# A change to a kernel

A Trainium2 kernel in raw Bass. Each change is traced through the code before it is run; then its result is given, and at the end why.

## The inputs

From the reference program:

~~~python
D_MODEL = 1024
BATCH = 1
SEQ = 256
DEPTH = 2
DEC_BATCH = 8
DEC_SEQ = 1
PAST_LEN = 2048
PAGE_SIZE = 128
LRU_WIDTH = D_MODEL
LRU_HEADS = 16
LRU_BLOCK = LRU_WIDTH // LRU_HEADS
CONV_A_WIDTH = 4
LRU_C = 8.0
SC_WIDTH = D_MODEL
CONV_B_WIDTH = 3
PLE_DIM = 256
D_FF = 3 * D_MODEL
N_EXPERTS = 8
TOP_K = 2
D_FF_EXPERT = 3 * D_MODEL // 2
N_DENSE = (DEPTH + 1) // 2
N_MOE = DEPTH // 2
EPS = 1e-6
IN_COLS = 2 * LRU_WIDTH + 3 * SC_WIDTH + 2 * D_MODEL
SPLIT_IDX = (LRU_WIDTH, 2 * LRU_WIDTH, 2 * LRU_WIDTH + SC_WIDTH,
             2 * LRU_WIDTH + 2 * SC_WIDTH, 2 * LRU_WIDTH + 3 * SC_WIDTH,
             2 * LRU_WIDTH + 3 * SC_WIDTH + D_MODEL)
kernel_name = "hawk_shortconv_parallel_hybrid_step"
~~~

The reference program's inputs, by name, type and shape:

~~~text
x_prompt: float32 [1, 256, 1024]
x_sample: float32 [8, 1, 1024]
state_lru_h: float32 [2, 8, 1024]
state_conv_a: float32 [2, 8, 3, 1024]
state_conv_b: float32 [2, 8, 2, 1024]
p_prompt: float32 [2, 1, 256, 256]
p_sample: float32 [2, 8, 1, 256]
norm_mix: float32 [2, 1024]
w_in: float32 [2, 1024, 7168]
conv_a_w: float32 [2, 4, 1024]
conv_a_b: float32 [2, 1024]
lru_wx: float32 [2, 16, 64, 64]
lru_bx: float32 [2, 1024]
lru_wa: float32 [2, 16, 64, 64]
lru_ba: float32 [2, 1024]
lru_lambda: float32 [2, 1024]
w_a_out: float32 [2, 1024, 1024]
conv_b_w: float32 [2, 3, 1024]
w_b_out: float32 [2, 1024, 1024]
w_o: float32 [2, 1024, 1024]
norm_ffn: float32 [2, 1024]
ffn_w_gu: float32 [1, 1024, 6144]
ffn_w_dn: float32 [1, 3072, 1024]
router: float32 [1, 1024, 8]
moe_w_gu: float32 [1, 8, 1024, 3072]
moe_w_dn: float32 [1, 8, 1536, 1024]
norm_ple: float32 [2, 1024]
w_ple_gate: float32 [2, 1024, 1024]
w_ple_proj: float32 [2, 256, 1024]
final_norm: float32 [1024]
~~~

## The kernel

This version passes the check below. Parts that the changes do not touch are left out, as marked.

~~~python
import math
from contextlib import ExitStack
import concourse.bass as bass
from concourse import mybir
F32 = mybir.dt.float32
F16 = mybir.dt.float16
ALU = mybir.AluOpType
ACT = mybir.ActivationFunctionType
AX = mybir.AxisListType
P = 128
SEQ, NSAMP, D, LAYERS = 256, 8, 1024, 2
T = SEQ + NSAMP
C = D // P
HEADS, HB = 16, 64
PLE, PC = 256, 2
FF, FE, NE = 3072, 1536, 8
EPS = 1e-6
WS, XS = 256.0, 16.0
UNSCALE = 1.0 / (WS * XS)
SLOTS = 4
# ... lines 21 to 27 stand in the diff
N_MIX = [0, MIX_U + (FFN_IT + 3) * SEC + SEC]
N_GU = N_MIX[0] + MIX_U
# ... lines 30 to 35 stand in the diff
A_EXT = 3 + T + 24
B_EXT = 2 + T + 16
def row_table():
    at, out = 0, {}
    for name, n in (("norm_mix", 2), ("conv_a_w", 8), ("conv_a_b", 2), ("lru_bx", 2), ("lru_ba", 2),
                    ("lru_lambda", 2), ("conv_b_w", 6), ("norm_ffn", 2), ("norm_ple", 2), ("final_norm", 1),
                    ("state_lru_h", 16), ("state_conv_a", 48), ("state_conv_b", 32)):
        out[name] = (at, n)
        at += n
# ... lines 45 to 51 stand in the diff
        def sb(name, shape, dt=F32):
            return ctx.enter_context(nc.sbuf_tensor(name, shape, dt))
        def sem(name):
            return ctx.enter_context(nc.semaphore(name))
        raw = sb("raw", [P, SLOTS, UNIT])
        wh = sb("wh", [P, SLOTS, UNIT], F16)
        wl = sb("wl", [P, SLOTS, UNIT], F16)
        h = sb("h", [P, C, T])
        xa = sb("xa", [P, C, A_EXT])
        ub = sb("ub", [P, C, B_EXT])
        ya = sb("ya", [P, C, T])
# ... lines 63 to 66 left out
        xn = sb("xn", [P, 2, C, T], F16)
        ga = sb("ga", [P, 2, C, T], F16)
        gb = sb("gb", [P, 2, C, T], F16)
# ... lines 70 to 72 left out
        ot = sb("ot", [P, 2, 2, T])
        var = sb("var", [P, T])
        std = sb("std", [P, T])
        rstd = sb("rstd", [P, T])
        rtmp = sb("rtmp", [P, T])
        ident = sb("ident", [P, P])
        ones = sb("ones", [P, P])
# ... lines 80 to 89 left out
        smq = sb("smq", [P, C, NSAMP])
        st = sb("st", [P, C, 30])
# ... lines 92 to 97 stand in the diff
        top = sb("top", [P, 3])
        den = sb("den", [P, 3])
        pr = sb("pr", [P, 3, NE])
# ... lines 101 to 105 left out
        hid = w1[:].rearrange("p a c t -> p (a c t)").bitcast(F16).rearrange("p (s c t) -> p s c t", s=2, c=24)
        w1_flat = w1[:].rearrange("p a c t -> p (a c t)")
        vrows = w1_flat[:, 0:D]
# ... lines 109 to 116 stand in the diff
        pair_u, pair_w = pair2[:, 0], pair2[:, 1]
        plew = side[:].rearrange("p a c n -> p (a c n)").rearrange("p (k n) -> p k n", k=PC)
        acc = ctx.enter_context(nc.psum_tensor("acc", [P, 4, 512], F32))
        aux = ctx.enter_context(nc.psum_tensor("aux", [P, 4, 512], F32))
        w_loaded = [sem(f"w_loaded{i}") for i in range(SLOTS)]
        hi_done, lo_done = sem("hi_done"), sem("lo_done")
        unit_mm = sem("unit_mm")
        evac_done = sem("evac_done")
        aux_full, aux_done = sem("aux_full"), sem("aux_done")
        ot_free, pair_free = sem("ot_free"), sem("pair_free")
        dv = sem("dv")
        vec_step, act_step = sem("vec_step"), sem("act_step")
        const_ready = sem("const_ready")
        small_loaded, x_loaded, p_loaded = sem("small_loaded"), sem("x_loaded"), sem("p_loaded")
        side_loaded = sem("side_loaded")
        sq_ready = sem("sq_ready")
        nf_ready, nh_ready, xn_ready = sem("nf_ready"), sem("nh_ready"), sem("xn_ready")
        ua_ready = sem("ua_ready")
# ... lines 135 to 144 stand in the diff
        AX_NORM, AX_GATES, AX_STATES, AX_PLE = [], [], [], []
        at = AX_P
        for l in range(LAYERS):
# ... lines 148 to 150 left out
            AX_NORM.append(AX_STATES[-1] + 1)
# ... lines 152 to 158 stand in the diff
        AX_NORM.append(at + 1)
# ... lines 160 to 162 left out
        def _(sp):
# ... lines 164 to 166 left out
            def load(n, src, slot, k, it=None, step=0):
                cols = src.shape[-1]
                if it is not None:
                    sp.wait_ge(hi_done, it * step + (n - LEAD))
                    sp.wait_ge(lo_done, it * step + (n - LEAD))
                elif n >= SLOTS:
                    sp.wait_ge(hi_done, n - LEAD)
                    sp.wait_ge(lo_done, n - LEAD)
                dst = raw[:, slot, 0:k * cols].rearrange("p (c m) -> p c m", c=k)
                sp.dma_start(dst, src).then_inc(w_loaded[slot], 16)
# ... lines 177 to 209 left out
            dn = a["moe_w_dn"][0].rearrange("e (c p) m -> p e c m", p=P)
            with sp.Fori(0, NE) as e:
                for u in range(MOE_GU):
                    col = (u % 2) * FE + (u // 2) * 256
# ... lines 214 to 221 stand in the diff
            sp.dma_start(o["y_prompt"][0, P:2 * P, :], yrows[:, 1, :]).then_inc(y_out, 16)
            sp.dma_start(o["y_sample"][:, 0, :], yrows[0:NSAMP, 2, :]).then_inc(y_out, 16)
            sp.wait_ge(y_out, 48)
        @block.gpsimd
        def _(pool):
            nc.gpsimd.memset(side[:], 0.0).then_inc(const_ready, 1)
            nc.gpsimd.memset(ident[:], 0.0).then_inc(const_ready, 1)
            nc.gpsimd.memset(ones[:], 1.0).then_inc(const_ready, 1)
            nc.gpsimd.memset(eps[:], EPS).then_inc(const_ready, 1)
            nc.gpsimd.memset(tiny[:], 1e-30).then_inc(const_ready, 1)
            nc.gpsimd.memset(xa[:, :, 0:3], 0.0).then_inc(const_ready, 1)
# ... lines 233 to 243 stand in the diff
                    for k in range(2):
                        at = k * HB
                        pool.dma_start(side[at:at + HB, g, :, at:at + HB], heads[k]).then_inc(side_loaded, 16)
# ... lines 247 to 250 left out
            for l in range(LAYERS):
# ... lines 252 to 254 left out
                for dst, r, n in ((o["conv_a_prompt"][l, 0], 0, 3), (o["conv_a_sample"][l, :, 2, :], 3, NSAMP),
                                  (o["conv_b_prompt"][l, 0], 11, 2), (o["conv_b_sample"][l, :, 1, :], 13, NSAMP),
                                  (o["lru_h_prompt"][l], 21, 1), (o["lru_h_sample"][l], 22, NSAMP)):
                    pool.dma_start(dst, rows[r:r + n, :]).then_inc(rows_out, 16)
# ... lines 259 to 266 stand in the diff
        def _(pe):
            ax = [0]
            def aux_bank():
                i = ax[0]
                ax[0] += 1
                if i >= 4:
                    pe.wait_ge(aux_done, i - 3)
                return aux[:, i % 4, :]
            def unit(n, slot, half, x, k_chunks, cols, x0=0, at=None, it=None, step=0):
                extra = 0 if it is None else it * step
                if it is not None:
                    pe.wait_ge(evac_done, extra + (n - 1))
                    pe.wait_ge(hi_done, extra + (n + 1))
# ... lines 280 to 286 stand in the diff
                tl = wl[:, slot, 0:k_chunks * cols].rearrange("p (c m) -> p c m", c=k_chunks)
                for m in range(cols // P):
                    bank = acc[:, 2 * half + m, 0:T]
# ... lines 290 to 306 left out
            def norm_stats():
                k = norms[0]
                norms[0] += 1
                bank = aux_bank()
                for c in range(C):
                    if c % 2 == 0:
# ... lines 313 to 319 stand in the diff
                for c in range(4):
                    last = nc.tensor.transpose(bank[:, c * P:c * P + N_ROWS], vrows[0:N_ROWS, (4 * g + c) * P:(4 * g + c + 1) * P],
                                               ident[0:N_ROWS, 0:N_ROWS])
                last.then_inc(aux_full, 1)
# ... lines 324 to 375 left out
            ple(0, N_PLE[0])
            mixer(1)
# ... lines 378 to 403 stand in the diff
            for t, (lo, n) in enumerate(((0, P), (P, P), (SEQ, NSAMP))):
                for g in range(2):
                    bank = aux_bank()
# ... lines 407 to 410 left out
        def _(act):
# ... lines 412 to 429 left out
            def aux_bank():
                i = ax[0]
                ax[0] += 1
                act.wait_ge(aux_full, i + 1)
                return aux[:, i % 4, :]
            def hi(n, size=UNIT, it=None, step=0, slot=None):
                s = n % SLOTS if slot is None else slot
                extra = 0 if it is None else it * step
                turn = 16 * (n // SLOTS + 1)
                act.wait_ge(w_loaded[s], turn if it is None else it * (16 * step // SLOTS) + turn)
                if n >= SLOTS:
                    act.wait_ge(unit_mm, (n - LEAD) if it is None else extra + (n - LEAD))
                nc.scalar.activation(wh[:, s, 0:size], raw[:, s, 0:size], ACT.Copy, scale=WS).then_inc(hi_done, 1)
            def psum_ready(n, it=None, step=0):
                act.wait_ge(unit_mm, n + 1 if it is None else it * step + (n + 1))
                return acc[:, 2 * (n % 2):2 * (n % 2) + 2, 0:T]
# ... lines 446 to 462 left out
            def evac(n, dst, func=ACT.Copy, scale=UNSCALE):
                nc.scalar.activation(dst, psum_ready(n), func, scale=scale).then_inc(evac_done, 1)
            def evac_ot(n):
                if ots[0] >= 2:
# ... lines 467 to 473 stand in the diff
                nc.scalar.activation(vec[:, 4 * g:4 * g + 4, 0:N_ROWS],
                                     aux_bank().rearrange("p (c r) -> p c r", c=4)[:, :, 0:N_ROWS],
                                     ACT.Copy).then_inc(aux_done, 1)
# ... lines 477 to 552 left out
            def gate_up(n, u, p, it, step, pairs):
                src = psum_ready(n, it, step)
                s = p % 2
                if u % 2 == 0:
                    act.wait_ge(pair_free, it * pairs + (prs[0] + p + 1))
                    nc.scalar.activation(pair_g[:, s], src, ACT.Copy, scale=UNSCALE)
                    nc.scalar.activation(pair_t[:, s], src, ACT.Tanh, scale=0.5 * UNSCALE).then_inc(evac_done, 1)
                else:
                    nc.scalar.activation(pair_u[:, s], src, ACT.Copy, scale=UNSCALE).then_inc(evac_done, 1)
# ... lines 562 to 573 left out
                    evac_ot(n)
            ple(0, N_PLE[0])
# ... lines 576 to 601 stand in the diff
                for g in range(2):
                    nc.scalar.activation(yrows[0:n, t, g * 512:(g + 1) * 512], aux_bank()[0:n, :],
                                         ACT.Copy).then_inc(aux_done, 1)
        @block.vector
        def _(vec_e):
# ... lines 607 to 610 left out
            def op(ins, s=dv, by=1):
                count[s] = count.get(s, 0) + by
                ins.then_inc(s, by)
                prev[0] = s
            def settle():
                s = prev[0]
                vec_e.wait_ge(s, count[s] if loop[0] is None else loop[0] * loop[1][s] + count[s])
            def lo(n, size=UNIT, it=None, step=0):
                s = n % SLOTS
                vec_e.wait_ge(hi_done, n + 1 if it is None else it * step + (n + 1))
# ... lines 621 to 627 stand in the diff
                vec_e.wait_ge(act_step, act_seen[0])
# ... lines 629 to 632 left out
            def square(i):
                op(V.tensor_tensor(sq[:, 2 * i:2 * i + 2, :], h[:, 2 * i:2 * i + 2, :], h[:, 2 * i:2 * i + 2, :],
                                   ALU.mult), sq_ready)
# ... lines 636 to 856 left out
            def ple(l, n):
                norm(v("norm_ple", l))
                vec_e.wait_ge(aux_done, AX_PLE[l])
                for u in range(SEC):
# ... lines 861 to 868 left out
                    op(V.scalar_tensor_tensor(out=h[:, s, :], in0=ya[:, s, :], scalar=0.5, in1=h[:, s, :],
# ... lines 870 to 889 stand in the diff
                    loop[:] = [it, rates]
                    body(it)
                loop[:] = [None, {}]
                for s, rate in rates.items():
                    assert count[s] - before.get(s, 0) == rate
                    count[s] += rate * (turns - 1)
# ... lines 896 to 905 left out
            for k in range(3):
                for u in range(SEC):
# ... lines 908 to 911 left out
                    if k == 2:
                        square(u)
# ... lines 914 to 919 stand in the diff
            op(V.tensor_tensor(pr[:], lg[:], top[:].unsqueeze(2).to_broadcast([P, 3, NE]), ALU.subtract), vec_step)
            for t in range(3):
# ... lines 922 to 928 left out
                op(V.tensor_tensor(cmp_a[:], cmp_a[:], cmp_b[:], ALU.add))
# ... lines 930 to 936 stand in the diff
            settle()
            op(V.tensor_reduce(den[:], pr[:], AX.X, ALU.add))
            settle()
            op(V.reciprocal(den[:], den[:]))
# ... lines 941 to 967 stand in the diff
        "w_in", "conv_a_w", "conv_a_b", "lru_wx", "lru_bx", "lru_wa", "lru_ba", "lru_lambda", "w_a_out", "conv_b_w",
        "w_b_out", "w_o", "norm_ffn", "ffn_w_gu", "ffn_w_dn", "router", "moe_w_gu", "moe_w_dn", "norm_ple",
# ... lines 970 to 989 left out
~~~

## The check

Each version is built for the chip and then run in the instruction-level simulator with its race detector on. The run must end, and the outputs must be finite and agree with the reference within bounds. A version can fail by a data race, a semaphore race, a deadlock, NaN or inf, wrong values, a read of memory that it has not written, or a refusal by the build. The simulator fills memory that was never written with NaN and refuses most reads of bytes that still belong to an earlier tile. The race detector takes semaphore waits and drains, with what follows from them, as order. Queue order serves between TensorE's matmuls and transposes, except in the row-tile case below; on another engine it does not order a compute instruction's write after an earlier compute instruction's read, whatever the distance. It also counts as data races, when nothing orders them, two engines on one PSUM bank and 32-partition quadrant, reads included; two matmuls from different row tiles of one tiling mode into one bank and quadrant; and two Pool instructions in which different Q7 cores both read or both write the same 16 partitions, the cores being counted from each operand's start partition. A wait on an engine's compute instruction covers its earlier compute instructions. Most reads of SBUF or PSUM bytes last written under another tensor's name are refused, padding included.

## Change 1, to the kernel above

~~~diff
--- before.py
+++ after.py
@@ -21,7 +21,12 @@
 UNIT = 2048
 LEAD = SLOTS - 1
 SEC = 4
-FFN_IT, MOE_GU, MOE_DN = FF // 512, 2 * FE // 256, D // P
+FFN_IT, MOE_GU, MOE_DN = FF // 512, 2 * FE // 256, 8
+EC = FE // P
+DN_K = EC // 4
+CAP = 96
+SPILLS = -(-T // CAP) - 1
+TOK = ((0, P), (P, P), (SEQ, NSAMP))
 MOE_U = MOE_GU + MOE_DN
 IN_SECTIONS = 7
 MIX_U = (IN_SECTIONS + 3) * SEC
@@ -30,6 +35,8 @@
 N_DN = N_GU + FFN_IT * SEC
 N_MOE = N_MIX[1] + MIX_U
 N_PLE = [N_DN + 3 * SEC, N_MOE + NE * MOE_U]
+MOE_EVAC = MOE_GU + 2
+UNCOUNTED = NE * (MOE_U - MOE_EVAC)
 N_END = N_PLE[1] + SEC
 IN_RUNS = [(1, 2, 1), (3, 1, 4), (4, 1, 3), (5, 2, 5)]
 GELU_C = math.sqrt(2.0 / math.pi)
@@ -45,7 +52,7 @@
     return out, at
 ROWS, N_ROWS = row_table()
 def moe_unit_size(u):
-    return UNIT if u % MOE_U < MOE_GU else 12 * P
+    return UNIT if u % MOE_U < MOE_GU else DN_K * 512
 def program(nc, a, o):
     ctx = ExitStack()
     with ctx:
@@ -92,6 +99,17 @@
         rows = sb("rows", [32, D])
         rt = sb("rt", [P, C, NE])
         lg = sb("lg", [P, 3, NE])
+        prs = sb("prs", [P, 3, NE + 1, 2], F16)
+        prs_e = sb("prs_e", [P, 3, 2], F16)
+        iota = sb("iota", [P, CAP])
+        slot_id = sb("slot_id", [P, 1])
+        pos = sb("pos", [P, 3, NE + 1])
+        over = sb("over", [NE, 1])
+        flag = sb("flag", [1, 1], mybir.dt.int32)
+        spare = sb("spare", [1, 1])
+        csr = sb("csr", [P, 2])
+        csl = sb("csl", [P, 1])
+        identh = sb("identh", [P, P], F16)
         cmp_a = sb("cmp_a", [P, NE, NE])
         cmp_b = sb("cmp_b", [P, NE, NE])
         rank = sb("rank", [P, 3, NE])
@@ -109,8 +127,23 @@
         xrows = w1_flat[:, D:D + 3 * D].rearrange("p (t n) -> p t n", t=3)
         prows = w1_flat[:, 4 * D:4 * D + 3 * LAYERS * PLE].rearrange("p (l t n) -> p l t n", l=LAYERS, t=3)
         yrows = w1_flat[:, 0:3 * D].rearrange("p (t n) -> p t n", t=3)
-        cx = w1_flat[:, 0:3 * NE * P].rearrange("p (t e n) -> p t e n", t=3, e=NE)
-        cb = ya
+        w1_half = w1_flat.bitcast(F16)
+        hid_e = w1_half[:, 0:2 * EC * CAP].rearrange("p (s c t) -> p s c t", s=2, c=EC)
+        at = 2 * EC * CAP
+        nt = w1_half[:, at:at + 6 * D].rearrange("p (s t n) -> p s t n", s=2, t=3)
+        at = (at + 6 * D) // 2
+        sel_f = w1_flat[:, at:at + T]
+        xg = ga[:].rearrange("p a c t -> p (a c t)")[:, 0:2 * C * CAP].rearrange("p (s c t) -> p s c t", s=2, c=C)
+        sel = ga[:].rearrange("p a c t -> p (a c t)")[:, 2 * C * CAP:2 * C * CAP + 3 * CAP].rearrange("p (t n) -> p t n", t=3)
+        ye = gb[:].rearrange("p a c t -> p (a c t)")[:, 0:2 * D].rearrange("p (s n) -> p s n", s=2)
+        sel_t = gb[:].rearrange("p a c t -> p (a c t)")[:, 2 * D:2 * D + T]
+        mask_t, cum = var[0:NE, :], rtmp[0:NE, :]
+        pb = ya
+        ow = xa[:].rearrange("p c t -> p (c t)")[:, 0:UNIT]
+        ub_flat = ub[:].rearrange("p c t -> p (c t)")
+        xg_f = ub_flat[:, 0:C * CAP].rearrange("p (c t) -> p c t", c=C)
+        hid_f = ub_flat[:, C * CAP:(C + EC) * CAP].rearrange("p (c t) -> p c t", c=EC)
+        y_f = ub_flat[:, (C + EC) * CAP:(C + EC) * CAP + P]
         pair = sa[:].rearrange("p (k s c) t -> p k s c t", k=2, s=2)
         pair_g, pair_t = pair[:, 0], pair[:, 1]
         pair2 = sg[:].rearrange("p (k s c) t -> p k s c t", k=2, s=2)
@@ -135,10 +168,20 @@
         ga_ready, gb_ready, xm_ready = sem("ga_ready"), sem("gb_ready"), sem("xm_ready")
         st_ready, rows_out = sem("st_ready"), sem("rows_out")
         hid_ready = sem("hid_ready")
-        cx_ready = sem("cx_ready")
+        mask_ready, pos_ready = sem("mask_ready"), sem("pos_ready")
+        sel_ready, selt_ready = sem("sel_ready"), sem("selt_ready")
+        gat_full, gat_done = sem("gat_full"), sem("gat_done")
+        sc_full, sc_done = sem("sc_full"), sem("sc_done")
+        csl_ready = sem("csl_ready")
+        ys_ready = sem("ys_ready")
+        sp_sel, sp_gat, sp_x, sp_csl = sem("sp_sel"), sem("sp_gat"), sem("sp_x"), sem("sp_csl")
+        sp_w, sp_used = sem("sp_w"), sem("sp_used")
+        sp_mm, sp_gu, sp_hid = sem("sp_mm"), sem("sp_gu"), sem("sp_hid")
+        sp_ye, sp_sc, sp_h, sp_pass = sem("sp_ye"), sem("sp_sc"), sem("sp_h"), sem("sp_pass")
         y_out, old_out = sem("y_out"), sem("old_out")
         def v(name, layer=0, k=0):
             return ROWS[name][0] + layer + k
+        N_CONST = 14 + NE
         AX_VEC = 2
         AX_H = AX_VEC + C
         AX_P = AX_H + LAYERS * PC
@@ -152,7 +195,10 @@
             at = AX_NORM[-1]
             if l == 1:
                 AX_LOGITS = at + 1
-                AX_CB = at = AX_LOGITS + NE
+                AX_NT = AX_LOGITS + 6
+                AX_MASK = AX_NT + 1
+                AX_POS = AX_MASK + 1
+                AX_PB = at = AX_POS + NE
             AX_NORM.append(at + 1)
             AX_PLE.append(AX_NORM[-1] + C)
             at = AX_PLE[-1]
@@ -214,8 +260,9 @@
                     load(n0 + u, gu[:, bass.ds(e, 1), :, col:col + 256].rearrange("p e c m -> p (e c) m"),
                          u % SLOTS, C, e, MOE_U)
                 for u in range(MOE_DN):
-                    load(n0 + MOE_GU + u, dn[:, bass.ds(e, 1), :, u * P:(u + 1) * P].rearrange("p e c m -> p (e c) m"),
-                         u % SLOTS, FE // P, e, MOE_U)
+                    half, k = u // 4, u % 4 * DN_K
+                    src = dn[:, bass.ds(e, 1), k:k + DN_K, half * 512:(half + 1) * 512]
+                    load(n0 + MOE_GU + u, src.rearrange("p e c m -> p (e c) m"), u % SLOTS, DN_K, e, MOE_U)
             matrix(a["w_ple_gate"][1], N_PLE[1])
             sp.wait_ge(aux_done, AX_OUT + 6)
             sp.dma_start(o["y_prompt"][0, 0:P, :], yrows[:, 0, :]).then_inc(y_out, 16)
@@ -233,11 +280,19 @@
             nc.gpsimd.memset(ub[:, :, 0:2], 0.0).then_inc(const_ready, 1)
             nc.gpsimd.memset(tri[:], 0.0).then_inc(const_ready, 1)
             nc.gpsimd.memset(lg[:], 0.0).then_inc(const_ready, 1)
-            pool.wait_ge(const_ready, 9)
+            nc.gpsimd.memset(pos[:], -1.0).then_inc(const_ready, 1)
+            nc.gpsimd.memset(prs[:], 0.0).then_inc(const_ready, 1)
+            nc.gpsimd.iota(iota[:], pattern=[[1, CAP]], base=0, channel_multiplier=0,
+                           allow_small_or_imprecise_dtypes=True).then_inc(const_ready, 1)
+            nc.gpsimd.iota(slot_id[:], pattern=[[0, 1]], base=0, channel_multiplier=1,
+                           allow_small_or_imprecise_dtypes=True).then_inc(const_ready, 1)
+            pool.wait_ge(const_ready, 13)
             nc.gpsimd.affine_select(out=ident[:], in_=ident[:], compare_op=ALU.not_equal, fill=1.0, base=0,
                                     pattern=[[-1, P]], channel_multiplier=1).then_inc(const_ready, 1)
             for e in range(1, NE):
                 nc.gpsimd.memset(tri[:, e, 0:e], 1.0).then_inc(const_ready, 1)
+            pool.wait_ge(const_ready, 14)
+            nc.gpsimd.tensor_copy(identh[:], ident[:]).then_inc(const_ready, 1)
             def side_gates(l):
                 for g, w in enumerate((a["lru_wx"], a["lru_wa"])):
                     heads = w[l].rearrange("(c two) i j -> two i c j", two=2)
@@ -259,8 +314,31 @@
                 if l + 1 < LAYERS:
                     pool.wait_ge(aux_full, AX_PLE[l])
                     nc.gpsimd.memset(side[:], 0.0).then_inc(const_ready, 1)
-                    pool.wait_ge(const_ready, 18)
+                    pool.wait_ge(const_ready, N_CONST + 1)
                     side_gates(l + 1)
+            pool.wait_ge(aux_done, AX_POS)
+            spilled = pool.value_load(flag[0:1, 0:1], min_val=0, max_val=1)
+            gu = a["moe_w_gu"][0].rearrange("e (c p) (g j m) -> p e g j c m", p=P, g=2, j=EC)
+            dn = a["moe_w_dn"][0].rearrange("e (c p) (j m) -> p e j c m", p=P, j=C)
+            with pool.If(spilled > 0):
+                with pool.Fori(0, SPILLS) as p:
+                    with pool.Fori(0, NE) as e:
+                        with pool.Fori(0, EC) as j:
+                            pool.wait_ge(sp_used, (p * NE + e) * (EC + C) + (j + 1))
+                            for g in range(2):
+                                src = gu[:, bass.ds(e, 1), g, bass.ds(j, 1), :, :]
+                                pool.dma_start(ow[:, g * 1024:(g + 1) * 1024].rearrange("p (c m) -> p c m", c=C),
+                                               src.rearrange("p e j c m -> p (e j c) m")).then_inc(sp_w, 16)
+                        with pool.Fori(0, C) as j:
+                            pool.wait_ge(sp_used, (p * NE + e) * (EC + C) + (j + (EC + 1)))
+                            src = dn[:, bass.ds(e, 1), bass.ds(j, 1), :, :]
+                            for g in range(2):
+                                c = EC // 2
+                                pool.dma_start(ow[:, g * c * P:(g + 1) * c * P].rearrange("p (c m) -> p c m", c=c),
+                                               src[:, :, :, g * c:(g + 1) * c].rearrange("p e j c m -> p (e j c) m")
+                                               ).then_inc(sp_w, 16)
+            with pool.Else():
+                pool.nop()
             pool.wait_ge(rows_out, 16 * 6 * LAYERS)
             pool.wait_ge(old_out, 32 * LAYERS)
         @block.tensor
@@ -280,7 +358,7 @@
                     pe.wait_ge(lo_done, extra + (n + 1))
                 else:
                     if n >= 2:
-                        pe.wait_ge(evac_done, n - 1)
+                        pe.wait_ge(evac_done, n - 1 - (UNCOUNTED if n >= N_PLE[1] else 0))
                     pe.wait_ge(hi_done, n + 1)
                     pe.wait_ge(lo_done, n + 1)
                 th = wh[:, slot, 0:k_chunks * cols].rearrange("p (c m) -> p c m", c=k_chunks)
@@ -313,7 +391,7 @@
                         pe.wait_ge(sq_ready, 4 * k + c // 2 + 1)
                     last = nc.tensor.matmul(bank[:, 0:T], ones[:], sq[:, c, :], start=(c == 0), stop=(c == C - 1))
                 last.then_inc(aux_full, 1)
-            pe.wait_ge(const_ready, 17)
+            pe.wait_ge(const_ready, N_CONST)
             pe.wait_ge(small_loaded, 16 * (len(ROWS) + 1))
             for g in range(2):
                 bank = aux_bank()
@@ -378,26 +456,145 @@
             norm_stats()
             pe.wait_ge(xn_ready, 4 * 5)
             bank = aux_bank()
-            for t, (lo, n) in enumerate(((0, P), (P, P), (SEQ, NSAMP))):
+            for t, (lo, n) in enumerate(TOK):
                 for c in range(C):
                     last = nc.tensor.matmul(bank[0:n, t * NE:(t + 1) * NE], nf[:, c, lo:lo + n], rt[:, c, :],
                                             start=(c == 0), stop=(c == C - 1))
             last.then_inc(aux_full, 1)
-            pe.wait_ge(cx_ready, 1)
+            for s in range(2):
+                for t, (lo, n) in enumerate(TOK):
+                    bank = aux_bank().bitcast(F16)
+                    for c in range(C):
+                        last = nc.tensor.transpose(bank[0:n, c * P:(c + 1) * P], xn[:, s, c, lo:lo + n], identh[:])
+                    last.then_inc(aux_full, 1)
+            pe.wait_ge(mask_ready, 1)
+            bank = aux_bank()
+            for t, (lo, n) in enumerate(TOK):
+                last = nc.tensor.transpose(bank[0:NE, lo:lo + n], rank[0:n, t, :], ident[0:n, 0:n])
+            last.then_inc(aux_full, 1)
+            pe.wait_ge(pos_ready, 1)
+            bank = aux_bank()
+            for t, (lo, n) in enumerate(TOK):
+                nc.tensor.transpose(bank[0:n, t * NE:(t + 1) * NE], cum[:, lo:lo + n], ident[0:NE, 0:NE])
+            nc.tensor.matmul(bank[0:1, 3 * NE:3 * NE + 1], over[:], ones[0:NE, 0:1], start=True,
+                             stop=True).then_inc(aux_full, 1)
             for e in range(NE):
                 bank = aux_bank()
-                for t, (lo, n) in enumerate(((0, P), (P, P), (SEQ, NSAMP))):
-                    last = nc.tensor.matmul(bank[:, lo:lo + n], cx[0:n, t, e, :], ident[0:n, 0:n], start=True, stop=True)
-                last.then_inc(aux_full, 1)
-            n0 = N_MOE
+                nc.tensor.matmul(bank[0:CAP, 0:T], ident[0:NE, e:e + 1].to_broadcast([NE, CAP]), cum, start=True,
+                                 stop=True).then_inc(aux_full, 1)
+            pe.wait_ge(aux_done, AX_PB)
+            spilled = pe.value_load(flag[0:1, 0:1], min_val=0, max_val=1)
+            with pe.If(spilled > 0):
+                with pe.Fori(0, SPILLS) as p:
+                    with pe.Fori(0, NE) as e:
+                        q = p * NE + e
+                        pe.wait_ge(sp_sel, q + 1)
+                        pe.wait_ge(sp_h, q * C + 1)
+                        for c in range(C):
+                            bank = aux[:, c // 4, (c % 4) * CAP:(c % 4 + 1) * CAP]
+                            for i in range(6):
+                                t, n = i // 2, TOK[i // 2][1]
+                                nc.tensor.matmul(bank, nt[0:n, i % 2, t, c * P:(c + 1) * P], sel[0:n, t, :],
+                                                 start=(i == 0), stop=(i == 5))
+                        for t, (_, n) in enumerate(TOK):
+                            last = nc.tensor.matmul(aux[0:CAP, 2, 0:2], sel[0:n, t, :], prs_e[0:n, t, :],
+                                                    start=(t == 0), stop=(t == 2))
+                        last.then_inc(sp_gat, 1)
+                        with pe.Fori(0, EC) as j:
+                            pe.wait_ge(sp_x, q + 1)
+                            pe.wait_ge(sp_w, (q * (EC + C) + j) * 32 + 32)
+                            pe.wait_ge(sp_gu, q * EC + (j + 1))
+                            for g in range(2):
+                                for k in range(C):
+                                    w = ow[:, g * 1024 + k * P:g * 1024 + (k + 1) * P]
+                                    last = nc.tensor.matmul(acc[:, g, 0:CAP], w, xg_f[:, k, :], start=(k == 0),
+                                                            stop=(k == C - 1))
+                            last.then_inc(sp_used, 1)
+                        with pe.Fori(0, C) as j:
+                            pe.wait_ge(sp_hid, (q + 1) * EC + 1)
+                            pe.wait_ge(sp_w, (q * (EC + C) + j) * 32 + (EC + 1) * 32)
+                            for k in range(EC):
+                                last = nc.tensor.matmul(acc[0:CAP, 2, 0:P], hid_f[:, k, :], ow[:, k * P:(k + 1) * P],
+                                                        start=(k == 0), stop=(k == EC - 1))
+                            last.then_inc(sp_used, 1)
+                            pe.wait_ge(sp_ye, q * C + (j + 1))
+                            pe.wait_ge(sp_h, q * C + (j + 1))
+                            nc.tensor.matmul(acc[:, 3, 0:T], y_f[0:CAP, :], sel_f[0:CAP, :], start=True,
+                                             stop=True).then_inc(sp_sc, 1)
+                pe.wait_ge(sp_h, SPILLS * NE * C + 1)
+            with pe.Else():
+                pe.nop()
+            def gather(adds):
+                for g in range(4):
+                    pe.wait_ge(sc_done, adds(g + 5))
+                    for c in (2 * g, 2 * g + 1):
+                        for s in range(2):
+                            at = (c % 2 * 2 + s) * CAP
+                            for t, (_, n) in enumerate(TOK):
+                                last = nc.tensor.matmul(aux[:, g, at:at + CAP], nt[0:n, s, t, c * P:(c + 1) * P],
+                                                        sel[0:n, t, :], start=(t == 0), stop=(t == 2))
+                    if g == 3:
+                        for t, (_, n) in enumerate(TOK):
+                            last = nc.tensor.matmul(aux[0:CAP, g, 4 * CAP:4 * CAP + 2], sel[0:n, t, :], prs_e[0:n, t, :],
+                                                    start=(t == 0), stop=(t == 2))
+                    last.then_inc(gat_full, 1)
+            def scatter(chunks, free):
+                for c in chunks:
+                    free(c)
+                    nc.tensor.matmul(aux[:, c % 4, 0:T], ye[0:CAP, 0, c * P:(c + 1) * P], sel_t[0:CAP, :],
+                                     start=True, stop=False)
+                    nc.tensor.matmul(aux[:, c % 4, 0:T], ye[0:CAP, 1, c * P:(c + 1) * P], sel_t[0:CAP, :],
+                                     start=False, stop=True).then_inc(sc_full, 1)
+            pe.wait_ge(sel_ready, 1)
+            gather(lambda i: i)
             with pe.Fori(0, NE) as e:
+                pe.wait_ge(gat_done, e * 4 + 4)
                 for u in range(MOE_GU):
-                    unit(n0 + u, u % SLOTS, u % 2, xn, C, 256, it=e, step=MOE_U)
+                    n = N_MOE + u
+                    pe.wait_ge(evac_done, e * MOE_EVAC + (n - 1))
+                    pe.wait_ge(hi_done, e * MOE_U + (n + 1))
+                    pe.wait_ge(lo_done, e * MOE_U + (n + 1))
+                    th = wh[:, u % SLOTS, :].rearrange("p (c m) -> p c m", c=C)
+                    tl = wl[:, u % SLOTS, :].rearrange("p (c m) -> p c m", c=C)
+                    for m in range(2):
+                        bank = acc[:, u % 2, m * CAP:(m + 1) * CAP]
+                        for k in range(C):
+                            hi, lo = th[:, k, m * P:(m + 1) * P], tl[:, k, m * P:(m + 1) * P]
+                            nc.tensor.matmul(bank, hi, xg[:, 0, k, :], start=(k == 0), stop=False)
+                            nc.tensor.matmul(bank, hi, xg[:, 1, k, :], start=False, stop=False)
+                            last = nc.tensor.matmul(bank, lo, xg[:, 0, k, :], start=False, stop=(k == C - 1))
+                    last.then_inc(unit_mm, 1)
+                    if u == 1:
+                        pe.wait_ge(ys_ready, e * 2 + 2)
+                        pe.wait_ge(selt_ready, e + 1)
+                        scatter(range(4), lambda i: None)
+                    if u == 3:
+                        scatter(range(4, 8), lambda i: pe.wait_ge(sc_done, e * 8 + (8 + i - 3)))
+                pe.wait_ge(sel_ready, e + 2)
+                gather(lambda i: e * 8 + (i + 8))
                 for u in range(MOE_DN):
-                    at = None
-                    if u == 0:
-                        at = {2 * i: (hid_ready, e * 6 + (12 + i + 1)) for i in range(6)}
-                    unit(n0 + MOE_GU + u, u % SLOTS, u % 2, hid, FE // P, P, at=at, it=e, step=MOE_U)
+                    n = N_MOE + MOE_GU + u
+                    half, k0 = u // 4, u % 4 * DN_K
+                    pe.wait_ge(hi_done, e * MOE_U + (n + 1))
+                    pe.wait_ge(lo_done, e * MOE_U + (n + 1))
+                    if k0 == 0:
+                        pe.wait_ge(ys_ready, e * 2 + (half + 1))
+                    th = wh[:, u % SLOTS, 0:DN_K * 512].rearrange("p (c m) -> p c m", c=DN_K)
+                    tl = wl[:, u % SLOTS, 0:DN_K * 512].rearrange("p (c m) -> p c m", c=DN_K)
+                    for k in range(DN_K):
+                        if half == 0 and (k0 + k) % 2 == 0:
+                            pe.wait_ge(hid_ready, e * 6 + (FFN_IT * 2 + (k0 + k) // 2 + 1))
+                        bank = acc[0:CAP, 2 + half, :]
+                        first, end = k0 + k == 0, k0 + k == EC - 1
+                        nc.tensor.matmul(bank, hid_e[:, 0, k0 + k, :], th[:, k, :], start=first, stop=False)
+                        nc.tensor.matmul(bank, hid_e[:, 0, k0 + k, :], tl[:, k, :], start=False, stop=False)
+                        last = nc.tensor.matmul(bank, hid_e[:, 1, k0 + k, :], th[:, k, :], start=False, stop=end)
+                    last.then_inc(unit_mm, 1)
+            pe.wait_ge(ys_ready, 2 * NE + 2)
+            pe.wait_ge(selt_ready, NE + 1)
+            pe.wait_ge(gat_done, 4 * NE + 4)
+            scatter(range(8), lambda i: pe.wait_ge(sc_done, 8 + 8 * NE + i - 3) if i >= 4 else None)
+            pe.wait_ge(sc_done, 8 * NE + 16)
             ple(1, N_PLE[1])
             norm_stats()
             pe.wait_ge(nf_ready, 4 * 7)
@@ -467,7 +664,7 @@
                     act.wait_ge(ot_free, ots[0] - 1)
                 evac(n, ot[:, ots[0] % 2])
                 ots[0] += 1
-            act.wait_ge(const_ready, 17)
+            act.wait_ge(const_ready, N_CONST)
             for n in range(LEAD):
                 hi(n)
             for g in range(2):
@@ -576,26 +773,88 @@
             mixer(1)
             stats()
             norm_hi()
-            nc.scalar.activation(lg[:, 0:2, :], aux_bank()[:, 0:2 * NE].rearrange("p (t e) -> p t e", e=NE), ACT.Copy)
-            nc.scalar.activation(lg[0:NSAMP, 2, :], aux[0:NSAMP, (ax[0] - 1) % 4, 2 * NE:3 * NE],
-                                 ACT.Copy).then_inc(aux_done, 1)
+            bank = aux_bank()
+            nc.scalar.activation(lg[:, 0:2, :], bank[:, 0:2 * NE].rearrange("p (t e) -> p t e", e=NE), ACT.Copy)
+            nc.scalar.activation(lg[0:NSAMP, 2, :], bank[0:NSAMP, 2 * NE:3 * NE], ACT.Copy).then_inc(aux_done, 1)
+            def rows_of_tokens(fills):
+                for i in fills:
+                    n = TOK[i % 3][1]
+                    nc.scalar.activation(nt[0:n, i // 3, i % 3, :], aux_bank().bitcast(F16)[0:n, :],
+                                         ACT.Copy).then_inc(aux_done, 1)
+            rows_of_tokens(range(4))
             from_vector()
             nc.scalar.activation(pr[:], pr[:], ACT.Exp).then_inc(*tell())
+            rows_of_tokens(range(4, 6))
+            nc.scalar.activation(mask_t, aux_bank()[0:NE, 0:T], ACT.Copy).then_inc(aux_done, 1)
+            bank = aux_bank()
+            for t, (_, n) in enumerate(TOK):
+                nc.scalar.activation(pos[0:n, t, 0:NE], bank[0:n, t * NE:(t + 1) * NE], ACT.Copy)
+            nc.scalar.activation(flag[:], bank[0:1, 3 * NE:3 * NE + 1], ACT.Sign).then_inc(aux_done, 1)
             for e in range(NE):
-                nc.scalar.activation(cb[:, e, :], aux_bank()[:, 0:T], ACT.Copy).then_inc(aux_done, 1)
-            n0 = N_MOE
-            ot0 = ots[0]
+                nc.scalar.activation(pb[0:CAP, e, :], aux_bank()[0:CAP, 0:T], ACT.Copy).then_inc(aux_done, 1)
+            act.wait_ge(aux_done, AX_POS)
+            spilled = act.value_load(flag[0:1, 0:1], min_val=0, max_val=1)
+            with act.If(spilled > 0):
+                with act.Fori(0, SPILLS) as p:
+                    with act.Fori(0, NE) as e:
+                        q = p * NE + e
+                        act.wait_ge(sp_gat, q + 1)
+                        for g in range(2):
+                            nc.scalar.activation(xg_f[:, 4 * g:4 * g + 4, :],
+                                                 aux[:, g, 0:4 * CAP].rearrange("p (c t) -> p c t", c=4),
+                                                 ACT.Copy, scale=1.0 / XS)
+                        nc.scalar.activation(csr[0:CAP, :], aux[0:CAP, 2, 0:2], ACT.Copy).then_inc(sp_x, 1)
+                        with act.Fori(0, EC) as j:
+                            act.wait_ge(sp_used, q * (EC + C) + (j + 2))
+                            act.wait_ge(sp_hid, q * EC + (j + 1))
+                            nc.scalar.activation(pair_g[:, 0, 0, 0:CAP], acc[:, 0, 0:CAP], ACT.Copy)
+                            nc.scalar.activation(pair_t[:, 0, 0, 0:CAP], acc[:, 0, 0:CAP], ACT.Tanh, scale=0.5)
+                            nc.scalar.activation(pair_u[:, 0, 0, 0:CAP], acc[:, 1, 0:CAP],
+                                                 ACT.Copy).then_inc(sp_gu, 1)
+                        with act.Fori(0, C) as j:
+                            act.wait_ge(sp_csl, q + 1)
+                            act.wait_ge(sp_used, q * (EC + C) + (j + (EC + 2)))
+                            nc.scalar.activation(y_f[0:CAP, :], acc[0:CAP, 2, 0:P], ACT.Identity,
+                                                 scale=csl[0:CAP, :]).then_inc(sp_ye, 1)
+                            act.wait_ge(sp_sc, q * C + (j + 1))
+            with act.Else():
+                act.nop()
+            def gathered(fills, seen):
+                for g in fills:
+                    act.wait_ge(gat_full, seen(g + 1))
+                    last = nc.scalar.activation(xg[:, :, 2 * g:2 * g + 2, :].rearrange("p s c t -> p c s t"),
+                                                aux[:, g, 0:4 * CAP].rearrange("p (c s t) -> p c s t", c=2, s=2),
+                                                ACT.Copy)
+                    if g == 3:
+                        last = nc.scalar.activation(csr[0:CAP, :], aux[0:CAP, g, 4 * CAP:4 * CAP + 2], ACT.Copy)
+                    last.then_inc(gat_done, 1)
+            gathered(range(4), lambda i: i)
             with act.Fori(0, NE) as e:
                 for u in range(MOE_GU):
-                    hi(n0 + u + LEAD, moe_unit_size(u + LEAD), e, MOE_U)
-                    gate_up(n0 + u, u, u // 2, e, MOE_U, 6)
+                    n = N_MOE + u
+                    hi(n + LEAD, moe_unit_size(u + LEAD), e, MOE_U)
+                    act.wait_ge(unit_mm, e * MOE_U + (n + 1))
+                    src = acc[:, u % 2, 0:2 * CAP].rearrange("p (c t) -> p c t", c=2)
+                    k = u // 2 % 2
+                    if u % 2 == 0:
+                        act.wait_ge(pair_free, e * 6 + (2 * FFN_IT + u // 2 + 1))
+                        nc.scalar.activation(pair_g[:, k, :, 0:CAP], src, ACT.Copy, scale=UNSCALE)
+                        nc.scalar.activation(pair_t[:, k, :, 0:CAP], src, ACT.Tanh,
+                                             scale=0.5 * UNSCALE).then_inc(evac_done, 1)
+                    else:
+                        nc.scalar.activation(pair_u[:, k, :, 0:CAP], src, ACT.Copy, scale=UNSCALE).then_inc(evac_done, 1)
                 for u in range(MOE_DN):
-                    hi(n0 + MOE_GU + u + LEAD, moe_unit_size(MOE_GU + u + LEAD), e, MOE_U)
-                    src = psum_ready(n0 + MOE_GU + u, e, MOE_U)
-                    act.wait_ge(ot_free, e * MOE_DN + (ot0 + u - 1))
-                    nc.scalar.activation(ot[:, (ot0 + u) % 2, 0, :], src[:, 0, :], ACT.Copy,
-                                         scale=UNSCALE).then_inc(evac_done, 1)
-            ots[0] += NE * MOE_DN
+                    n = N_MOE + MOE_GU + u
+                    hi(n + LEAD, moe_unit_size(MOE_GU + u + LEAD), e, MOE_U)
+                    if u < 2:
+                        gathered((2 * u, 2 * u + 1), lambda i: e * 4 + (i + 4))
+                    if u in (4, 7):
+                        half = u // 5
+                        act.wait_ge(unit_mm, e * MOE_U + (N_MOE + MOE_GU + 4 * half + 4))
+                        act.wait_ge(csl_ready, e + 1)
+                        act.wait_ge(sc_full, e * 8 + 8)
+                        nc.scalar.activation(ye[0:CAP, 0, half * 512:(half + 1) * 512], acc[0:CAP, 2 + half, :],
+                                             ACT.Identity, scale=csl[0:CAP, :]).then_inc(evac_done, 1)
             ple(1, N_PLE[1])
             stats()
             for t, n in enumerate((P, P, NSAMP)):
@@ -621,7 +880,8 @@
                 op(V.scalar_tensor_tensor(out=wl[:, s, 0:size], in0=raw[:, s, 0:size], scalar=WS,
                                           in1=wh[:, s, 0:size], op0=ALU.mult, op1=ALU.subtract), lo_done)
             def evacuated(n, it=None, step=0):
-                vec_e.wait_ge(evac_done, n + 1 if it is None else it * step + (n + 1))
+                n += 1 - (UNCOUNTED if n >= N_PLE[1] else 0)
+                vec_e.wait_ge(evac_done, n if it is None else it * step + n)
             act_seen = [0]
             def from_scalar():
                 act_seen[0] += 1
@@ -870,20 +1130,15 @@
                                               op0=ALU.mult, op1=ALU.add))
                     settle()
                     square(u)
-            def hidden(p, dst_hi, dst_lo, weight=None):
-                k = p % 2
-                op(V.scalar_tensor_tensor(out=pair_w[:, k], in0=pair_t[:, k], scalar=1.0, in1=pair_g[:, k],
-                                          op0=ALU.add, op1=ALU.mult))
-                settle()
-                if weight is not None:
-                    op(V.tensor_tensor(pair_w[:, k], pair_w[:, k], weight, ALU.mult))
-                    settle()
-                op(V.scalar_tensor_tensor(out=pair_w[:, k], in0=pair_w[:, k], scalar=0.5 * XS, in1=pair_u[:, k],
-                                          op0=ALU.mult, op1=ALU.mult), pair_free)
-                settle()
-                op(V.tensor_copy(dst_hi, pair_w[:, k]))
-                settle()
-                op(V.tensor_tensor(dst_lo, pair_w[:, k], dst_hi, ALU.subtract), hid_ready)
+            def hidden(p, dst_hi, dst_lo, n=T):
+                w, t, g, u = (x[:, p % 2, :, 0:n] for x in (pair_w, pair_t, pair_g, pair_u))
+                op(V.scalar_tensor_tensor(out=w, in0=t, scalar=1.0, in1=g, op0=ALU.add, op1=ALU.mult))
+                settle()
+                op(V.scalar_tensor_tensor(out=w, in0=w, scalar=0.5 * XS, in1=u, op0=ALU.mult, op1=ALU.mult), pair_free)
+                settle()
+                op(V.tensor_copy(dst_hi, w))
+                settle()
+                op(V.tensor_tensor(dst_lo, w, dst_hi, ALU.subtract), hid_ready)
             def run_loop(turns, rates, body):
                 before = dict(count)
                 with vec_e.Fori(0, turns) as it:
@@ -914,6 +1169,8 @@
             ple(0, N_PLE[0])
             mixer(1)
             norm(v("norm_ffn", 1))
+            op(V.memset(ye[0:CAP], 0.0), ys_ready, 2)
+            op(V.memset(sel_t[0:CAP, :], 0.0), selt_ready)
             vec_e.wait_ge(aux_done, AX_LOGITS)
             op(V.tensor_reduce(top[:], lg[:], AX.X, ALU.max))
             settle()
@@ -930,7 +1187,7 @@
                 settle()
                 op(V.tensor_reduce(rank[:, t, :], cmp_a[:], AX.X, ALU.add))
                 settle()
-            op(V.tensor_scalar(rank[:], rank[:], 1.5, None, ALU.is_lt))
+            op(V.tensor_scalar(rank[:], rank[:], 1.5, None, ALU.is_lt), mask_ready)
             settle()
             from_scalar()
             op(V.tensor_tensor(pr[:], pr[:], rank[:], ALU.mult))
@@ -941,27 +1198,107 @@
             settle()
             op(V.tensor_tensor(pr[:], pr[:], den[:].unsqueeze(2).to_broadcast([P, 3, NE]), ALU.mult))
             settle()
-            op(V.tensor_copy(cx.rearrange("p t e n -> p (t e) n"),
-                             pr[:].rearrange("p t e -> p (t e)").unsqueeze(2).to_broadcast([P, 3 * NE, P])), cx_ready)
-            vec_e.wait_ge(aux_done, AX_CB)
+            op(V.tensor_scalar(prs[:, :, 0:NE, 0], pr[:], XS, None, ALU.mult))
+            settle()
+            op(V.scalar_tensor_tensor(out=prs[:, :, 0:NE, 1], in0=pr[:], scalar=XS, in1=prs[:, :, 0:NE, 0],
+                                      op0=ALU.mult, op1=ALU.subtract))
+            vec_e.wait_ge(aux_done, AX_MASK)
+            op(V.tensor_tensor_scan(out=cum, data0=mask_t, data1=mask_t, initial=0.0, op0=ALU.add, op1=ALU.max))
+            settle()
+            op(V.tensor_scalar(over[:], cum[:, T - 1:T], float(CAP), None, ALU.is_gt))
+            settle()
+            op(V.tensor_tensor(cum, cum, mask_t, ALU.mult))
+            settle()
+            op(V.tensor_scalar(cum, cum, -1.0, None, ALU.add), pos_ready)
+            def one_hot(e, sig):
+                for t in range(3):
+                    op(V.tensor_scalar(sel[:, t, :], iota[:], pos[:, t, bass.ds(e, 1)], None, ALU.is_equal))
+                op(V.tensor_copy(prs_e[:], prs[:, :, bass.ds(e, 1), :].rearrange("p t e s -> p t (e s)")), sig)
+            vec_e.wait_ge(aux_done, AX_POS)
+            vec_e.wait_ge(aux_done, AX_PB)
+            spilled = vec_e.value_load(flag[0:1, 0:1], min_val=0, max_val=1)
+            with vec_e.If(spilled > 0):
+                for s in (sp_gu, sp_hid, sp_h, sp_used):
+                    V.memset(spare[:], 0.0).then_inc(s, 1)
+                with vec_e.Fori(0, SPILLS) as p:
+                    V.tensor_scalar(pos[:], pos[:], -float(CAP), None, ALU.add)
+                    V.tensor_scalar(pb[0:CAP], pb[0:CAP], -float(CAP), None, ALU.add).then_inc(sp_pass, 1)
+                    with vec_e.Fori(0, NE) as e:
+                        q = p * NE + e
+                        vec_e.wait_ge(sp_pass, p + 1)
+                        for t in range(3):
+                            V.tensor_scalar(sel[:, t, :], iota[:], pos[:, t, bass.ds(e, 1)], None, ALU.is_equal)
+                        V.tensor_copy(prs_e[:], prs[:, :, bass.ds(e, 1), :].rearrange("p t e s -> p t (e s)"))
+                        V.tensor_scalar(sel_f[0:CAP, :], pb[0:CAP, bass.ds(e, 1), :].rearrange("p e t -> p (e t)"),
+                                        slot_id[0:CAP, :], None, ALU.is_equal).then_inc(sp_sel, 1)
+                        vec_e.wait_ge(sp_x, q + 1)
+                        V.scalar_tensor_tensor(out=csl[0:CAP, :], in0=csr[0:CAP, 0:1], scalar=1.0, in1=csr[0:CAP, 1:2],
+                                               op0=ALU.mult, op1=ALU.add).then_inc(sp_csl, 1)
+                        with vec_e.Fori(0, EC) as j:
+                            vec_e.wait_ge(sp_gu, q * EC + (j + 2))
+                            V.scalar_tensor_tensor(out=pair_w[:, 0, 0, 0:CAP], in0=pair_t[:, 0, 0, 0:CAP], scalar=1.0,
+                                                   in1=pair_g[:, 0, 0, 0:CAP], op0=ALU.add,
+                                                   op1=ALU.mult).then_inc(sp_mm, 1)
+                            vec_e.wait_ge(sp_mm, q * EC + (j + 1))
+                            dst = hid_f[:, bass.ds(j, 1), :].rearrange("p c t -> p (c t)")
+                            V.scalar_tensor_tensor(out=dst, in0=pair_w[:, 0, 0, 0:CAP], scalar=0.5,
+                                                   in1=pair_u[:, 0, 0, 0:CAP], op0=ALU.mult,
+                                                   op1=ALU.mult).then_inc(sp_hid, 1)
+                        with vec_e.Fori(0, C) as j:
+                            vec_e.wait_ge(sp_sc, q * C + (j + 1))
+                            hc = h[:, bass.ds(j, 1), :].rearrange("p c t -> p (c t)")
+                            V.scalar_tensor_tensor(out=hc, in0=acc[:, 3, 0:T], scalar=1.0 / XS, in1=hc,
+                                                   op0=ALU.mult, op1=ALU.add).then_inc(sp_h, 1)
+                V.tensor_scalar(pos[:], pos[:], float(CAP * SPILLS), None, ALU.add)
+                V.tensor_scalar(pb[0:CAP], pb[0:CAP], float(CAP * SPILLS), None, ALU.add).then_inc(sp_pass, 1)
+                vec_e.wait_ge(sp_pass, SPILLS + 1)
+            with vec_e.Else():
+                vec_e.nop()
+            def slot_weights():
+                op(V.tensor_tensor(csl[0:CAP, :], csr[0:CAP, 0:1], csr[0:CAP, 1:2], ALU.add))
+                settle()
+                op(V.tensor_scalar(csl[0:CAP, :], csl[0:CAP, :], UNSCALE, None, ALU.mult), csl_ready)
+            def add_scattered(c, seen):
+                vec_e.wait_ge(sc_full, seen(c + 1))
+                op(V.scalar_tensor_tensor(out=h[:, c, :], in0=aux[:, c % 4, 0:T], scalar=1.0 / XS, in1=h[:, c, :],
+                                          op0=ALU.mult, op1=ALU.add), sc_done)
+            op(V.memset(spare[:], 0.0), sc_done, 8)
+            one_hot(0, sel_ready)
+            vec_e.wait_ge(gat_done, 4)
+            slot_weights()
             def expert(e):
                 for u in range(MOE_U):
                     n = N_MOE + u
                     lo(n + LEAD, moe_unit_size(u + LEAD), e, MOE_U)
                     if u < MOE_GU and u % 2:
-                        evacuated(n, e, MOE_U)
                         p = u // 2
-                        hidden(p, hid[:, 0, 2 * p:2 * p + 2, :], hid[:, 1, 2 * p:2 * p + 2, :],
-                               cb[:, bass.ds(e, 1), :].to_broadcast([P, 2, T]))
-                    if u >= MOE_GU:
-                        evacuated(n, e, MOE_U)
-                        c = u - MOE_GU
-                        op(V.tensor_tensor(h[:, c, :], h[:, c, :], ot[:, (ots[0] + c) % 2, 0, :], ALU.add), ot_free)
-            run_loop(NE, {lo_done: MOE_U, dv: 3 * 6, pair_free: 6, hid_ready: 6, ot_free: MOE_DN}, expert)
-            ots[0] += NE * MOE_DN
-            settle()
-            for i in range(C // 2):
-                square(i)
+                        vec_e.wait_ge(evac_done, e * MOE_EVAC + (n + 1))
+                        hidden(p, hid_e[:, 0, 2 * p:2 * p + 2, :], hid_e[:, 1, 2 * p:2 * p + 2, :], CAP)
+                    if 2 <= u < 6:
+                        for c in (2 * u - 4, 2 * u - 3):
+                            add_scattered(c, lambda i: e * 8 + i)
+                    if u == 6:
+                        op(V.tensor_scalar(sel_t[0:CAP, :], pb[0:CAP, bass.ds(e, 1), :].rearrange("p e t -> p (e t)"),
+                                           slot_id[0:CAP, :], None, ALU.is_equal), selt_ready)
+                    if u == 7:
+                        one_hot(e + 1, sel_ready)
+                    if u in (MOE_GU + 5, MOE_U - 1):
+                        half = (u - MOE_GU) // 6
+                        vec_e.wait_ge(evac_done, e * MOE_EVAC + (N_MOE + MOE_GU + half + 1))
+                        s = slice(half * 512, (half + 1) * 512)
+                        op(V.scalar_tensor_tensor(out=ye[0:CAP, 1, s], in0=acc[0:CAP, 2 + half, :],
+                                                  scalar=csl[0:CAP, :], in1=ye[0:CAP, 0, s],
+                                                  op0=ALU.mult, op1=ALU.subtract), ys_ready)
+                settle()
+                vec_e.wait_ge(gat_done, e * 4 + 8)
+                slot_weights()
+            run_loop(NE, {lo_done: MOE_U, dv: 2 * 6 + 3 + 1, pair_free: 6, hid_ready: 6, ys_ready: 2, sc_done: 8,
+                          selt_ready: 1, sel_ready: 1, csl_ready: 1}, expert)
+            for c in range(C):
+                add_scattered(c, lambda i: NE * 8 + i)
+                if c % 2:
+                    settle()
+                    square(c // 2)
             ple(1, N_PLE[1])
             norm(v("final_norm"), split=False)
 _INS = ["x_prompt", "x_sample", "state_lru_h", "state_conv_a", "state_conv_b", "p_prompt", "p_sample", "norm_mix",
~~~

### Trace

1. Hunks in order.
   - Constants: CAP=96, EC=12, DN_K=3, SPILLS=2, MOE_EVAC=14, UNCOUNTED=48.
   - New small SBUF tensors: prs, pos, iota, flag, csl, identh and others. Views over w1, ga, gb, ya, xa, ub, var and rtmp.
   - New semaphores and a new AX count. SP down loads become [3,512]. Pool gets more constants and a spill branch.
   - PE, ACT and DVE: tokens are transposed, positioned, gathered (aux 0-3), run per expert (acc 0,1 gate/up; acc 2,3 down) and scattered (aux 0-3).
   - `hidden` loses its weight; evac counts change.

2. Views. `hid` has 2*24*264 = 12672 halves, so w1 is at least 6336 floats. hid_e takes 2304 halves and nt 6144, giving at=4224 floats; sel_f ends at 4488. ga and gb have 4224 halves each: xg 1536 + sel 288; ye 2048 + sel_t 264. ub has 8*282=2256 floats against 2048 used; xa has 2328 against 2048. All fit, and each view keeps its tensor's name. The SBUF total cannot be formed with declarations left out; visible growth is about 1.5 KB.

3. Constants. There are 9 old increments, then 4 new ones: 13. `affine_select` makes 14, seven tri memsets 21, identh 22 = `N_CONST`. Does `pool.wait_ge(const_ready, 14)` cover ident? The fourteenth Pool increment is affine_select, later ones follow on the same engine, and a wait covers earlier instructions. The side memset is number 23, matching `N_CONST + 1`.

4. aux fills. After logits: 6 nt, 1 mask, 1 pos, 8 pb, matching AX_POS and AX_PB. An fp16 transpose bank holds 1024 halves = 2 KiB, output dtype fp16 from fp16 xn, unit step and even runs. nt at t=2 is written on partitions 0-7 and read as `nt[0:n, ...]`. ACT waits for Exp's input after fill 4; DVE produces that from lg alone, so no cycle forms. `prs[0]` in ACT's `gate_up` needs a local list; its definition is left out.

5. Positions. The scan gives (mask+state) max mask, a running count. `over` reads it before the multiply, with a settle between. cum*mask-1 yields slot or -1. Pos is preset to -1, so partitions 8-127 at t=2 match nothing; index NE is -1 too, so one_hot(8) is finite. pb broadcasts row e through an ident column. PE reads cum after `pos_ready`, whose instruction follows `over`.

6. Branch. Every engine that branches waits for AX_POS or AX_PB before `value_load` of flag, which ACT's Sign writes with that increment. Spill, if taken:
   - sp_used, sp_gu, sp_hid and sp_h start at 1 from DVE.
   - Pool j=0 waits 1, PE waits 32 on sp_w and 1 on sp_gu, ACT waits sp_used 2, DVE sp_gu 2. For q=1, Pool waits 21 = 1+20.
   - acc[2] is rewritten only after sp_ye; acc[3] after sp_h. The last sp_h is 129 = SPILLS*NE*C+1.
   - pos and pb are restored by +192, then `wait_ge(sp_pass, 3)`.
   
   Two increments from different engines on one semaphore are chained by these waits, so no wait can be met by the wrong one.

7. First gather. PE waits sc_done 5..8; the spare memset gives 8. Each bank holds 4*96+2=386 columns at most, groups one after another. ACT waits gat_full 1..4. The aux banks were last read for pb, and PE waited AX_PB. DVE then waits gat_done 4 for csl.

8. Gate/up banks. Expert 0, u=0 waits evac N_MOE-1, so unit N_MOE-2 (acc 0,1) is evacuated; the last earlier unit sits in acc 2,3. u=1 waits N_MOE. Middle u=6 waits for u=4's evacuation. Expert 1, u=0 waits N_MOE+13, beyond all 12 gate/up evacuations of expert 0. pair_free uses 12+u//2+1; the dense layer had 12 pairs, so parity holds.

9. Scatter in expert e. PE after u=1 waits ys_ready 2e+2 and selt_ready e+1; at e=0 the memsets of ye and sel_t give 2 and 1, so zeros are scattered. gat_done 4e+4 frees aux from ACT. c=4 waits sc_done 8e+9 = c 0 added. Does DVE reach that add while PE holds? DVE u=2 needs hi of unit 5, which needs units 0 and 1 only. c=6 needs DVE at u=3, whose `hidden` needs unit 3, already issued before `scatter(range(4, 8)...)`. No cycle.

10. Next gather. It waits sel_ready e+2 (one_hot at u=7) and sc_done 8e+13..16, one for each bank's last add. DVE rewrites sel at u=7 after having seen gat_done 4e+4 the trip before. xg is rewritten after gat_full, which follows PE's gate/up. csr is rewritten after a chain through sel_ready, issued after DVE's `slot_weights`. sel_t at u=6 follows sc_full 8e+8.

11. Down. Unit 12 waits ys_ready 2e+1, unit 16 waits 2e+2: the previous expert's DVE reads of acc 2 and 3. hid_ready waits 6e+12+pair+1. ACT at u=4 sees units 12-15, csl_ready e+1 and sc_full 8e+8 before writing ye. DVE at u=17 and 19 waits evac N_MOE+14e+13 and +14, so ACT and DVE never share a bank in time. The `settle()` before `slot_weights` closes csl's write after read on DVE.

12. Is the same-engine write after read closed in `hidden`? pair_w[k] is read by hid_ready's op of pair p-2; pair p-1's settles wait on later DVE increments, which cover it. h[:, c] is updated once per expert with many settles between.

13. lo_done 20, dv 16, pair_free 6, hid_ready 6, ys_ready 2, sc_done 8, the others 1. The assertion holds.

14. Exit. PE waits ys_ready 18, selt_ready 9, gat_done 36; the final sc_done is 8+64+8=80 = 8*NE+16 before aux is reused. evac total is short by 8*6=48, and both `unit` and `evacuated` subtract UNCOUNTED. The ot buffers drop 64 uses on both sides, leaving parity alone.

15. Values. acc is 4096 times y, csl is 16w/4096, so ye is 16wy; the add scales by 1/16. Hi and lo parts are both kept, one-hot gathers are exact, and ordering by slot loses no token since spills take the rest. In the spill, xg_f is scaled 1/16 and csl stays 16w: the same result.

16. No fault follows from the printed lines. The riskiest new access is the sharing of aux banks 0-3 by gather (ACT) and scatter (DVE); `pe.wait_ge(sc_done, adds(g + 5))` and `pe.wait_ge(gat_done, e * 4 + 4)` close it. Residual doubt lies in the unseen space sum and the builder's view of the broadcast stationary operand. The forecast is a pass.

Verdict before the run: it passes the check (chance of passing: 77 in 100).

### Result

The version passed the check.

## Why change 1 passed

A near version failed with a data race:

~~~text
RaceCondition: Single-core race (core 0)
WRITE(rtmp) without proper synchronization with prior op READ(rtmp) which is DVE instruction #652, but this WRITE is only synchronized with DVE instructions through #651.
Prior Instruction I-8601 : DVE TensorScalarPtr wait:S[dv]>=354 out=[dt.float32@over_set:[[1, 8], [1, 1]]] in=[dt.float32@rtmp_set+263:[[264, 8], [1, 1]], 96] op0=AluOpType.is_gt reverse0=False op1=AluOpType.bypass reverse1=False apply_transpose=False is_tensor_scalar_addr=False is_scalar_tensor_tensor=False is_tensor_tensor_scan=False negate_second_output=False  update:S[dv]++1
[cut]
~~~

From that version to this one (the hunks that bear on the fault; 6 others are left out):

~~~diff
--- before.py
+++ after.py
@@ -1207,4 +1207,5 @@
             settle()
             op(V.tensor_scalar(over[:], cum[:, T - 1:T], float(CAP), None, ALU.is_gt))
+            settle()
             op(V.tensor_tensor(cum, cum, mask_t, ALU.mult))
             settle()
~~~

The easiest place to break was the in-place slot numbering on DVE. `over` is computed by `ALU.is_gt` from `cum[:, T - 1:T]`, and the next op, `op(V.tensor_tensor(cum, cum, mask_t, ALU.mult))`, overwrites all of `cum`, a view of `rtmp`. The `settle()` between them waits for the compare's own dv increment, so the read has ended before the write.

The near version lacks that `settle()`. Its message fits: the prior read I-8601 is `is_gt` against 96 (CAP) on `rtmp` at offset 263 (T - 1), over 8 partitions, with output in `over`. It is DVE #652, and the later write is synchronized only through #651. The writer is not printed; it is likely the multiply, whose last wait would then be the one before the compare. The rule is the checker's, stated with the check: on an engine other than TensorE, queue order does not order a compute instruction's write after an earlier compute instruction's read, whatever the distance.

Whether the missing wait would harm a chip is not run. The Trainium skill's VectorE page measures stale same-engine reads after writes, not this write after a read, and its PSUM page calls the VectorE queue strict FIFO.

The trace in hindsight. The forecast was right. Step 5 decided it: "`over` reads it before the multiply, with a settle between". Step 16 ranked the aux banks as riskiest instead; its two waits do hold.

False in step 2: "visible growth is about 1.5 KB". The new tensors add 108+12+384+4+108+4+4+4+8+4+256 = 896 bytes per partition before padding.

These counts hold: 22 constants, sp_h 129, dv rate 16, sc_done 80, UNCOUNTED 48.

Step 8's parity claim leaves out that expert 0 first waits for pair_free 13 while the dense layer's pairs give 12; the rest must come from lines left out. Step 4's `prs` list also rests on left-out lines. The pass settles the space sum and the broadcast stationary operand for the build and simulator.

To carry over. When a change updates a buffer in place on VectorE, list every earlier reader of it on that same engine, even a one-column read. For each, find a wait on that reader's own increment or a later one, or a drain, or what follows from them, before the overwrite.
